# A change to a kernel

A Trainium2 kernel in raw Bass. Each change is traced through the code before it is run; then its result is given, and at the end why.

## The inputs

From the reference program:

~~~python
D_MODEL = 1024
BATCH = 1
SEQ = 256
DEPTH = 2
HEAD_DIM = 64
ROPE_THETA = 10000.0
NORM_EPS = 1e-6
NEG_INF = -1e30
D_FF = 4 * D_MODEL
Q_BLOCK = 128
MAX_POS_OFFSET = 4096
MLA_HEADS = 8
MLA_Q_RANK = 384
MLA_KV_RANK = 256
MLA_NOPE = 64
MLA_ROPE = 32
MLA_V = 64
DIL_CONFIGS = ((128, 1), (512, 4), (2048, 16))
DIL_GROUPS = len(DIL_CONFIGS)
DIL_HEADS = 4
DIFF_HEADS = 4
DIFF_DIM = 64
MOBA_HEADS = 8
MOBA_BLOCK = 256
MOBA_TOPK = 3
MOBA_Q_CHUNK = 32
N_EVEN = (DEPTH + 1) // 2
N_ODD = DEPTH // 2
EVEN_IN = MLA_Q_RANK + MLA_KV_RANK + MLA_ROPE + 3 * DIL_GROUPS * DIL_HEADS * HEAD_DIM
EVEN_OUT = MLA_HEADS * MLA_V + DIL_HEADS * HEAD_DIM
ODD_IN = 3 * DIFF_HEADS * 2 * DIFF_DIM + 3 * MOBA_HEADS * HEAD_DIM
ODD_OUT = DIFF_HEADS * 2 * DIFF_DIM + MOBA_HEADS * HEAD_DIM
GRID_W = 64
CTX_LEN = 256
N_EVEN_2 = (DEPTH + 1) // 2
N_ODD_2 = DEPTH // 2
C_HYENA = D_MODEL // 2
C_NA = D_MODEL - C_HYENA
NA_HEAD_DIM = 32
NA_HEADS = C_NA // NA_HEAD_DIM
NA_WIN_R = 8
def setup_inputs(seed=0):
    out = dict(first_inputs(seed))
    for name, value in second_inputs(seed + 1).items():
        if name != "x":
            out[name + "_2"] = value
    return out
def setup_inputs(seed=0):
    import zlib
    import numpy as np
    out = dict(_drawn_inputs(seed))
    spreads = {}
    factors = {'mla_q_lat_norm': 3.303,
     'mla_q_norm': 2.969,
     'mla_k_norm': 2.714,
     'dil_q_norm': 4.504,
     'dil_k_norm': 3.349,
     'diff_k_norm': 4.126,
     'moba_q_norm': 3.867,
     'moba_k_norm': 4.651,
     'hy_short_b_2': 2.991,
     'hy_f_freq_2': 4.273,
     'na_rpb_2': 8.479,
     'final_g_2': 8.3,
     'b_router_2': 2.951}
    for name, (base, spread) in spreads.items():
        noise = np.random.default_rng([zlib.crc32(name.encode()), seed]).standard_normal(out[name].shape)
        drawn = base * np.exp(spread * noise) if base else spread * noise
        out[name] = __import__('jax').numpy.asarray(drawn.astype(out[name].dtype))
    for name, factor in factors.items():
        out[name] = (out[name] * factor).astype(out[name].dtype)
    return out
~~~

## The kernel

This version passes the check below. Parts that the changes do not touch are left out, as marked.

~~~python
from contextlib import ExitStack
import numpy as np
import concourse.bass as bass
from concourse import mybir
F32 = mybir.dt.float32
I32 = mybir.dt.int32
ALU = mybir.AluOpType
ACT = mybir.ActivationFunctionType
X_AXIS = mybir.AxisListType.X
D = 1024
EPS = 1e-6
NEG = -1e30
SLOT = 4096
NSLOT = 4
TWO_PI = 6.283185307179586
MAGIC = 12582912.0
class Queue:
    def __init__(self, eng, sem, chain):
        self.eng, self.sem, self.chain = eng, sem, chain
        self.count = 0
        self.seen = {}
        self.last = None
    def need(self, tokens):
        for t in tokens:
            if t is None:
                continue
            if isinstance(t, list):
                self.need(t)
                continue
            sem, value = t
            if self.seen.get(id(sem), 0) < value:
                self.seen[id(sem)] = value
                self.eng.wait_ge(sem, value)
    def op(self, fn, *after, inc=True):
        if self.chain:
            self.need([self.last])
        self.need(after)
        ins = fn(self.eng)
        if inc:
            self.count += 1
            ins.then_inc(self.sem, 1)
            self.last = (self.sem, self.count)
        return self.last
    def dma(self, out, in_, sem, total, *after):
        self.need(after)
        self.eng.dma_start(out, in_).then_inc(sem, 16)
        return (sem, total)
class Buf:
    def __init__(self, ap):
        self.ap = ap
        self.free = []
# ... lines 52 to 77 left out
    def rows(time, which):
        fr = np.arange(256)[None, :]
        w = 2 * np.pi * ((time[:, None] * fr) % 512) / 512
        if which == "re":
            return np.cos(w)
        im = -np.sin(w)
        if which == "im":
            im[:, 0] = np.cos(np.pi * time)
        if which == "im0":
            im[:, 0] = 0.0
        return im
# ... lines 89 to 107 left out
def lay(inputs):
    rpb = np.asarray(inputs["na_rpb_2"])[0]
    r, c = np.arange(256) // 64, np.arange(256) % 64
    start = np.clip(c - 8, 0, 48)
    ok = (c[None, :] >= start[:, None]) & (c[None, :] < start[:, None] + 16)
    ri = r[None, :] - r[:, None] + 7
    ci = np.clip(c[None, :] - c[:, None] + 15, 0, 30)
    bias = np.where(ok[None], rpb[:, ri, ci], np.float32(NEG))
    w = np.asarray(inputs["w_router_2"])[0]
    return {"na_bias": np.ascontiguousarray(bias.transpose(1, 0, 2).reshape(256, 4096)),
            "router": np.ascontiguousarray(w.reshape(8, 128, 8).transpose(1, 0, 2).reshape(128, 64)),
            **pack_tables_2()}
def build(nc, a, dbg=None):
    ctx = ExitStack()
    with ctx:
        _build(nc, a, ctx, dbg or {})
def _build(nc, a, ctx, dbg):
    sbuf = ctx.enter_context(nc.sbuf_tensor("sbuf", [128, 52900], F32))
    psum = ctx.enter_context(nc.psum_tensor("psum", [128, 4096], F32))
    sem = lambda name: ctx.enter_context(nc.semaphore(name))
    S = Queue(nc.sync, sem("q_sp"), False)
    T = Queue(nc.tensor, sem("q_pe"), False)
    V = Queue(nc.vector, sem("q_dve"), True)
    A = Queue(nc.scalar, sem("q_act"), True)
    G = Queue(nc.gpsimd, sem("q_pool"), True)
    top = [0]
    def region(words):
        r = sbuf[:, top[0]:top[0] + words]
        top[0] += words
        return r
    def v3(ap, n):
        return ap.rearrange("p (a b) -> p a b", a=n)
    ring = [region(SLOT) for _ in range(NSLOT)]
    X = v3(region(2048), 2)
    XN = v3(region(2048), 2)
    HT = v3(region(2048), 8)
    grow_r = region(4096)
    GROW = [grow_r[:, 1024 * i:1024 * i + 1024] for i in range(4)]
    acc_r = region(2048)
    ACC = [Buf(acc_r[:, 512 * i:512 * i + 512]) for i in range(4)]
    IDENT = region(128)
    ONES = region(128)
    TRI = region(128)
    IOTA = region(128)
    MB_ = region(384)
    IB_ = region(64)
    TABS = region(1856)
    SM = region(800)
    ROWS = region(128)
    VC = region(128)
    sc = region(52900 - top[0])
    DMASK = sc[:, 0:768]
    small = [0]
    def tiny(words):
        r = SM[:, small[0]:small[0] + words]
        small[0] += words
        assert small[0] <= 800
        return r
    bank = [Buf(psum[:, 512 * i:512 * i + 512]) for i in range(8)]
    s_const, s_vec = sem("s_const"), sem("s_vec")
    n_const, n_vec = [0], [0]
    def const(dst, src):
        n_const[0] += 16
        A.dma(dst, src, s_const, n_const[0])
    SS = tiny(64)
    RS = tiny(64)
    INVF = tiny(32)
    LAM = tiny(8)
    MODC = [[tiny(8) for _ in range(4)] for _ in range(4)]
    CTXC = [tiny(8) for _ in range(2)]
    row_n = [0]
    row_zero = G.op(lambda e: e.memset(ROWS, 0.0))
    def rows_of(src, at=None):
        n, w = src.shape
        r = row_n[0] if at is None else at
        row_n[0] = r + n
        n_vec[0] += 16
        A.dma(ROWS[r:r + n, 0:w], src, s_vec, n_vec[0], row_zero)
        return VC[:, r:r + n]
# ... lines 187 to 189 left out
    CC = rows_of(fold(a["c_ctx_2"]))
    NW = [rows_of(fold(a[n][l])) for l in range(2) for n in ("norm_mix", "norm_mlp")]
    NW += [rows_of(fold(a["norm_g_2"][l, k])) for l in range(2) for k in range(2)]
    QLN = rows_of(fold(a["mla_q_lat_norm"][0]))
    KVLN = rows_of(fold(a["mla_kv_lat_norm"][0]))
    SUBLN = rows_of(fold(a["diff_subln"][0]))
    rows_of(a["positions"][0].rearrange("(k p) -> k p", p=128).bitcast(F32), 96)
    POS = VC[:, 96:98]
    FB1 = rows_of(a["hy_f_b1_2"])
    FB2 = rows_of(a["hy_f_b2_2"])
    FFREQ = rows_of(a["hy_f_freq_2"][0])
# ... lines 201 to 205 left out
    bank[0].free = [vecs]
# ... lines 207 to 222 left out
    MASKB = MB_.bitcast(BF16)
    IDB = IB_.bitcast(BF16)
    V.op(lambda e: e.tensor_copy(MASKB, DMASK), consts)
    maskb = V.op(lambda e: e.tensor_copy(IDB, IDENT))
    CAUSB = MASKB[:, 128:256]
# ... lines 228 to 230 left out
    class Tile:
        def __init__(self, i, nk, nn, ready):
            self.i, self.nk, self.nn, self.ready = i, nk, nn, ready
            self.ap = ring[i][:, 0:nk * nn].rearrange("p (k n) -> p k n", k=nk)
        def done(self, *tokens):
            ring_free[self.i] = list(tokens)
    def load(w, k0, nk, n0, nn):
        i = ring_n[0] % NSLOT
        use = ring_n[0] // NSLOT + 1
        ring_n[0] += 1
        t = Tile(i, nk, nn, (s_ring[i], 16 * use))
        src = w[k0 * 128:(k0 + nk) * 128, n0:n0 + nn].rearrange("(k p) n -> p k n", p=128)
        assert ring_free[i] is not None
        S.dma(t.ap, src, s_ring[i], 16 * use, ring_free[i])
        ring_free[i] = None
        return t
    silu1 = A.op(lambda e: e.activation(C1, C1, ACT.Silu), vecs)
    A.op(lambda e: e.activation(C2, C2, ACT.Silu), vecs)
    siluc = A.op(lambda e: e.activation(CC, CC, ACT.Silu), vecs)
    s_bias = [sem(f"s_bias{i}") for i in range(4)]
    acc_n = [0]
    grow_free = [[] for _ in range(4)]
    mod_ready = {}
    def seeded(bias):
        i = acc_n[0] % 4
        use = acc_n[0] // 4 + 1
        acc_n[0] += 1
        b = ACC[i]
        z = G.op(lambda e, b=b: e.memset(b.ap, 0.0), b.free)
        r = G.dma(b.ap[0:1, :], bias, s_bias[i], 16 * use, z)
        return b, r
    def accumulate(b, ready, t, col):
        for k in range(8):
            last = V.op(lambda e, k=k: e.scalar_tensor_tensor(
                out=b.ap, in0=t.ap[:, k, :], scalar=col[:, k:k + 1], in1=b.ap,
                op0=ALU.mult, op1=ALU.add), t.ready, ready, siluc)
        return last
    def to_columns(b, done, ps, dst, j, plus):
        for c in range(4):
            tok = T.op(lambda e: e.matmul(ps.ap[:, 128 * c:128 * c + 128], b.ap[:, 128 * c:128 * c + 128],
                                          ONES, start=True, stop=True), done, c_ones, ps.free, inc=(c == 3))
        b.free = [tok]
# ... lines 273 to 280 left out
        ps.free = [r]
        return r
    ADA = [("ada_w", "ada_b", 0), ("ada_w", "ada_b", 1), ("w_ada_2", "b_ada_2", 0), ("w_ada_2", "b_ada_2", 1)]
# ... lines 284 to 287 left out
        bias = a[bn][l:l + 1, 512 * j:512 * j + 512]
        b, ready = seeded(bias)
        done = accumulate(b, ready, t, C1 if layer < 2 else C2)
# ... lines 291 to 298 left out
        which, half = j // 2, j % 2
        b, done = accs[0]
# ... lines 301 to 316 left out
    def ada(n, upto=48):
        for _ in range(n):
            if ada_next[0] < upto:
                ada_start(*pending[ada_next[0]])
                ada_next[0] += 1
                if len(open_) > 1:
                    ada_end(*open_.pop(0), bank[7])
    def mod(layer, which):
        while len(mod_ready.get((layer, which), [])) < 2:
            if not open_:
                ada(1)
            ada_end(*open_.pop(0), bank[7])
        return mod_ready[(layer, which)]
    def rstd_of(ss, rs, n, *after):
        t = V.op(lambda e: e.tensor_scalar(ss, ss, 1.0 / n, EPS, ALU.mult, ALU.add), *after)
        t = A.op(lambda e: e.activation(ss, ss, ACT.Sqrt), t)
        return V.op(lambda e: e.reciprocal(rs, ss), t)
    def norm_rows(x, xn, d, *after):
        for b in range(2):
            t = A.op(lambda e, b=b: e.activation(xn[:, b, :], x[:, b, :], ACT.Square,
                                                 accum_out=SS[:, b:b + 1]), *after)
        t = rstd_of(SS[:, 0:2], RS[:, 0:2], d, t)
        for b in range(2):
            t = V.op(lambda e, b=b: e.tensor_scalar(xn[:, b, :], x[:, b, :], RS[:, b:b + 1], None,
                                                    ALU.mult), t)
        return t
    def turn(src, dst, nch, banks, mul, add, *after, rows=128):
        toks = []
        for c in range(0, nch, 2):
# ... lines 346 to 370 left out
    def modulated(layer, k, x_ready, ht_free, meanwhile=None):
        mod(layer, (1, 4)[k])
        t = norm_rows(X, XN, D, x_ready)
        if meanwhile:
            meanwhile()
        which = (0, 1) if k == 0 else (3, 4)
        return turn(lambda b, c: XN[:, b, 128 * c:128 * c + 128], HT, 8, [bank[0], bank[1]],
                    MODC[layer][2 * k + 1], MODC[layer][2 * k],
                    t, mod(layer, which[0]), mod(layer, which[1]), ht_free)
    evac_n = [0]
    def evacuate(out, ps, tok, *after):
        evac_n[0] += 1
        if evac_n[0] % 2:
            r = V.op(lambda e: e.tensor_copy(out, ps), tok, *after)
        else:
            r = A.op(lambda e: e.copy(out, ps), tok, *after)
        return r
    rot = [0]
    def rbank(lo=4, n=3):
        rot[0] += 1
        return bank[lo + rot[0] % n]
    def project(lhs, kc, w, n, put, after, between=None, lo=2, nb=5):
        per = SLOT // 512
        for n0 in range(0, n, 512):
# ... lines 395 to 409 left out
            if between:
                between(n0 // 512)
    def add_gated(row, mod_tok, b, n0, nn, ps, tok, tmp):
        r = V.op(lambda e: e.tensor_tensor(tmp[:, 0:nn], ps, row[:, n0:n0 + nn], ALU.mult), tok, mod_tok)
        r2 = V.op(lambda e: e.tensor_tensor(X[:, b, n0:n0 + nn], X[:, b, n0:n0 + nn], tmp[:, 0:nn],
                                            ALU.add), r)
        return r, r2
    def out_project(lhs, kc, w, layer, which, tmp, after, between=None):
        row_i = (2 * layer + (which == 5)) % 4
        row = GROW[row_i]
        for k0 in range(0, kc, 4):
# ... lines 421 to 438 left out
    TR = v3(TABS[:, 576:576 + 128], 2)
    COS = v3(TABS[:, 704:768], 2)
    SIN = v3(TABS[:, 768:832], 2)
    HALFPI = tiny(1)
    def sine(out, ang, tmp_n, tmp_r, quarter, *after):
        V.op(lambda e: e.tensor_scalar(tmp_n, ang, 1.0 / TWO_PI, 0.25 * quarter, ALU.mult, ALU.add), *after)
        V.op(lambda e: e.tensor_scalar(tmp_n, tmp_n, MAGIC, MAGIC, ALU.add, ALU.subtract))
# ... lines 446 to 459 left out
        V.op(lambda e, b=b: e.tensor_scalar(TR[:, b, 0:32], INVF, POS[:, b:b + 1], None, ALU.mult), consts)
# ... lines 461 to 465 left out
    rope = {}
    def rope_table(name, d, half, scale=None):
        w = wb[name]
        if scale:
# ... lines 470 to 472 left out
        tb = v3(TABS[:, tab_off[0]:tab_off[0] + 4 * half], 2)
# ... lines 474 to 488 left out
    def bc(ap, n, shape):
        return ap.unsqueeze(n).to_broadcast(shape)
    SQ_ = tiny(96)
    RQ_ = tiny(96)
    def stats(src, tmp, ss, *after):
        n, e_ = src.shape[1], src.shape[2]
        tv = tmp.ap[:, 0:n * e_].rearrange("p (n e) -> p n e", n=n)
        t = A.op(lambda e: e.activation(tv, src, ACT.Square), tmp.free, *after)
        t = V.op(lambda e: e.tensor_reduce(ss, tv, X_AXIS, ALU.add), t)
        tmp.free = [t]
        return t
    def rotate(E, src, rs, name, b, dr, t1, t2, *after):
        ta, tb, ready = rope[name]
        n, d = src.shape[1], src.shape[2]
# ... lines 503 to 512 left out
    ND = tiny(8)
    SUMS = tiny(8)
    def attention(jobs, P, PT, s_banks, t_banks, depth, between=None):
        n = len(jobs)
        st = [dict() for _ in jobs]
        def span(banks):
            f = bank.index(banks[0])
            return psum[:, 512 * f:512 * (f + len(banks))], [x for q in banks for x in q.free]
# ... lines 521 to 547 left out
        def two(i):
# ... lines 549 to 563 left out
            st[i]["r"] = r
        def three(i):
            j = jobs[i]
            if "pv" in j:
                toks = [st[q]["r"] for q in range(i + 1) if "r" in st[q]][-2:]
                t, r = j["pv"](toks)
                j["pt"][0].free = [t]
                if r:
                    ends.append(r)
# ... lines 573 to 582 left out
        return ends
    def head_rows(o_banks, h, per, dv, v, dst, both):
        r0 = dv * (h % per)
        ob = o_banks[(h // per) % len(o_banks)]
        def pv(pt, nkb):
            def f(toks):
                for kb in range(nkb):
                    q0 = 0 if (both or kb % 2 == 0) else 128
                    last = T.op(lambda e: e.matmul(ob.ap[r0:r0 + dv, q0:256], v(kb), pt[:, kb, q0:256],
                                                   start=(kb == 0), stop=(kb == nkb - 1)),
                                toks, ob.free, inc=(kb == nkb - 1))
                if h % per != per - 1:
                    return last, None
                r = evacuate(dst, ob.ap[:, 0:256], last)
                ob.free = [r]
                return last, r
            return f
        return pv
    def causal_jobs(qt, kt, pt, pv, after):
        out = []
        for b in range(2):
            w = 128 * (b + 1)
            out.append(dict(scores=[(qt(b), kt(w), 0, w, True, False), (IDB, CAUSB, 128 * b, 128, False, True)],
                            cols=w, blocks=[128 * k for k in range(b + 1)],
                            pt=(pt, v3(pt.ap, 2)[:, 0:b + 1, 128 * b:128 * b + 128]), after=after))
        out[1]["pv"] = pv(v3(pt.ap, 2), 2)
        return out
    hv = lambda ap, n: ap.rearrange("p (n e) -> p n e", n=n)
    dump_n = [0]
    dumps = []
    def dump(name, src, tok):
        if name in dbg:
            s_ = sem(f"s_d{len(dumps)}")
            dumps.append(S.dma(dbg[name], src, s_, 16, tok))
    ONEB = [[bank[i]] for i in range(8)]
    O = XN
    OT = HT
# ... lines 620 to 623 left out
    U = v3(sc[:, 0:6144], 2)
    KV = v3(sc[:, 6144:8192], 2)
    Q = v3(sc[:, 8192:9728], 2)
    QT = v3(sc[:, 9728:11776], 8)
    KT = v3(sc[:, 11776:13824], 8)
    QT2 = v3(sc[:, 13824:15360], 6)
    KT2 = v3(sc[:, 15360:16896], 6)
    TMP = [sc[:, 16896 + 384 * i:17280 + 384 * i] for i in range(4)]
    SQT = [Buf(sc[:, 18432 + 768 * i:19200 + 768 * i]) for i in range(2)]
    KF = U[:, :, 672:1440]
    LT = HT
# ... lines 635 to 637 left out
    lat = {}
    def put_u(b, n0, nn, ps, tok):
        r = evacuate(U[:, b, n0:n0 + nn], ps, tok)
        t_u.setdefault(n0, []).append(r)
        return r
# ... lines 643 to 664 left out
    DQ, DK, DV = 672, 672 + 768, 672 + 1536
    SD, RD = SQ_[:, 0:48], RQ_[:, 0:48]
# ... lines 667 to 678 left out
    qd, kvd = [], []
    def put_q(b, n0, nn, ps, tok):
        r = A.op(lambda e: e.copy(Q[:, b, n0:n0 + nn], ps), tok)
        qd.append(r)
        return r
    def put_kv(b, n0, nn, ps, tok):
        r = A.op(lambda e: e.copy(KV[:, b, n0:n0 + nn], ps), tok)
        kvd.append(r)
        return r
# ... lines 688 to 697 left out
    SM_, RM_ = SQ_[:, 48:80], RQ_[:, 48:80]
    SQM = [Buf(U[:, i, 0:384]) for i in range(2)]
    for x in SQM:
        x.free = [lat_turned]
    prep, mp = [], {}
    def k_parts(b, E):
        def f():
            cp = (lambda o, i, *w: A.op(lambda e: e.copy(o, i), *w)) if E is A else \
                 (lambda o, i, *w: G.op(lambda e: e.tensor_copy(o, i), *w))
            cp(hv(KF[:, b, :], 8)[:, :, 0:64], hv(KV[:, b, :], 8)[:, :, 0:64], kvd, dturned)
            mp[("kf", b)] = cp(hv(KF[:, b, :], 8)[:, :, 64:96], bc(U[:, b, 640:672], 1, [128, 8, 32]), u_done)
        return f
    def mla_stats(b, isk, h0):
        def f():
            src = (KF if isk else Q)[:, b, 96 * h0:96 * h0 + 384]
            i = 16 * b + 8 * isk + h0
            mp["s"] = stats(hv(src, 4), SQM[h0 // 4], SM_[:, i:i + 4], mp[("kf", b)], qd)
        return f
    def mla_rstd():
        mp["rs"] = rstd_of(SM_, RM_, 96, mp["s"])
    def mla_rotate(b, isk, h0):
        def f():
            src = (KF if isk else Q)[:, b, 96 * h0:96 * h0 + 384]
            i = 16 * b + 8 * isk + h0
            mp[(isk, b)] = rotate(V if b == 0 else G, hv(src, 4), RM_[:, i:i + 4], "mla_k_norm" if isk else "mla_q_norm",
                                  b, 32, TMP[2 * b], TMP[2 * b + 1], mp["rs"])
        return f
# ... lines 725 to 728 left out
    def some(i):
        for _ in range(3):
            if prep:
                prep.pop(0)()
    xnf = XN.rearrange("p a b -> p (a b)")
    P = [Buf(U[:, i, 1440:2208]) for i in range(2)]
    PT = [Buf(xnf[:, 0:1536]), Buf(sc[:, 18432:19968])]
    for x in P:
        x.free = [dturned]
    PT[0].free = [in_done]
    PT[1].free = SQT[0].free + SQT[1].free
    OB = [bank[6], bank[7]]
# ... lines 741 to 770 left out
    P = [Buf(sc[:, 16896 + 256 * i:17152 + 256 * i]) for i in range(4)]
    PT = [Buf(xnf[:, 512 * i:512 * i + 512]) for i in range(2)]
    for x in P:
        x.free = [mp[(1, 0)], mp[(1, 1)]]
    for x in PT:
        x.free = [dil_end]
# ... lines 777 to 783 left out
    xt = out_project(out_lhs, 6, a["even_w_out"][0], 0, 2, sc[:, 8192:8704], ot, between=lambda j: ada(1))
    dump("d_x0", X, xt)
    HID = v3(sc[:, 0:8192], 32)
    def mlp(l, layer, xt, tmp, upto, aside=None):
        ht = modulated(layer, 1, xt, (T.sem, T.count))
        hid = []
        tb = [Buf(tmp[:, 512 * i:512 * i + 512]) for i in range(2)]
# ... lines 791 to 815 left out
    xt = mlp(0, 0, xt, sc[:, 8192:9216], 34)
# ... lines 817 to 824 left out
    AT = [v3(sc[:, 6144 + 1024 * i:7168 + 1024 * i], 4) for i in range(4)]
    TMP = [sc[:, 10240 + 512 * i:10752 + 512 * i] for i in range(4)]
    P = [Buf(sc[:, 12288 + 256 * i:12544 + 256 * i]) for i in range(4)]
    PT = [Buf(sc[:, 13312 + 512 * i:13824 + 512 * i]) for i in range(2)]
    SQT = [Buf(sc[:, 14336 + 512 * i:14848 + 512 * i]) for i in range(2)]
    LV = sc[:, 15360:15616]
    bases = ((0, "diff_q_norm"), (512, "diff_k_norm"), (1536, "moba_q_norm"), (2048, "moba_k_norm"))
    for x in SQT:
        x.free = [(T.sem, T.count)]
    t_u = {}
    heads_ready = {}
    tt = [[] for _ in range(4)]
    def put_u1(b, n0, nn, ps, tok):
        r = evacuate(U[:, b, n0:n0 + nn], ps, tok)
        t_u.setdefault(n0, []).append(r)
        return r
    def heads(i):
        base, name = bases[i]
        ss, rs = SQ_[:, 16 * i:16 * i + 16], RQ_[:, 16 * i:16 * i + 16]
        for b in range(2):
            t = stats(hv(U[:, b, base:base + 512], 8), SQT[b], ss[:, 8 * b:8 * b + 8], t_u[base])
        t = rstd_of(ss, rs, 64, t)
        for b, E in ((0, V), (1, G)):
            heads_ready[(i, b)] = rotate(E, hv(U[:, b, base:base + 512], 8), rs[:, 8 * b:8 * b + 8], name, b, 64,
                                         TMP[2 * b], TMP[2 * b + 1], t)
    def turn_heads(i, banks):
        base = bases[i][0]
        tt[i] += turn(lambda b, c: U[:, b, base + 128 * c:base + 128 * c + 128], AT[i], 4, banks, None, None,
                      heads_ready[(i, 0)], heads_ready[(i, 1)])
# ... lines 854 to 878 left out
    SUBF = tiny(4)
# ... lines 880 to 882 left out
    def mix0(p, pa, sm, tok):
        first["p"], first["pa"] = p, pa
        first["t"] = G.op(lambda e: e.tensor_scalar(pa, pa, sm, None, ALU.mult), tok)
        return first["t"]
    def mix1(p, pa, sm, tok):
        V.op(lambda e: e.tensor_tensor(sm, sm, LAM[:, 2:3], ALU.mult), tok)
        t = V.op(lambda e: e.scalar_tensor_tensor(out=pa, in0=pa, scalar=sm, in1=first["pa"], op0=ALU.mult,
                                                  op1=ALU.add), first["t"])
        first["p"].free = [t]
        return t
    o_done = []
    def diff_pv(h, pt):
        def f(toks):
            ob = OB[h % 2]
            for b in range(2):
                for kb in range(b + 1):
                    last = T.op(lambda e: e.matmul(ob.ap[:, 128 * b:128 * b + 128], pt[:, kb, 128 * b:128 * b + 128],
                                                   U[:, kb, 1024 + 128 * h:1152 + 128 * h],
                                                   start=(kb == 0), stop=(kb == b)), toks, ob.free, t_u[1024],
                                inc=(b == 1 and kb == 1))
            r = evacuate(O[:, :, 128 * h:128 * h + 128], v3(ob.ap[:, 0:256], 2), last)
            ob.free = [r]
            o_done.append(r)
            return last, None
# ... lines 907 to 946 left out
    xt = out_project(out_lhs, 8, a["odd_w_out"][0], 1, 2, TMP[0], t1_ + t2_, between=lambda j: ada(1, 40))
    dump("d_x2", X, xt)
    VC2 = tiny(64)
    KH = v3(sc[:, 15236:20356], 5)
    ROWS2 = sc[:, 14464:14592]
    FW = sc[0:64, 9216:9600]
    H1 = sc[0:64, 9600:9856]
    TN = sc[0:64, 9856:10112]
    TA = sc[0:64, 10112:10368]
    W3 = sc[0:64, 10368:12416]
    WIN = v3(sc[:, 12416:13440], 2)
    NI = v3(sc[:, 13440:14464], 2)
    SW = [VC2[:, 12 * i:12 * i + 12] for i in range(3)]
    SB = VC2[:, 36:48]
    s_v2, s_f, s_f2, s_f3 = sem("s_v2"), sem("s_f"), sem("s_f2"), sem("s_f3")
    fil = {}
    def sine_layer(ps, b, i, tok):
        t = V.op(lambda e: e.tensor_scalar(TA, ps.ap[0:64, 0:256], b[0:64, 0:1], FFREQ[0:64, i:i + 1],
                                           ALU.add, ALU.mult), tok, vecs)
        ps.free = [t]
        return sine(H1, TA, TN, H1, 0, t)
# ... lines 968 to 991 left out
    xt = mlp(1, 1, xt, sc[:, 8192:9216], 46, aside=filters)
    dump("d_x3", X, xt)
    HR = sc[:, 0:4096].rearrange("p (b o s c) -> p b o s c", b=2, o=2, s=2)
    AB = sc[:, 4096:6144]
    CX = v3(sc[:, 6168:8216], 2)
    HTC = v3(sc[:, 11288:13336], 8)
# ... lines 998 to 1012 left out
        used = (V.sem, V.count)
# ... lines 1014 to 1051 left out
    UQ = v3(sc[:, 0:3072], 2)
    ZT = v3(sc[:, 3072:6168], 12)
    ZC = v3(sc[:, 6168:9240], 12)
    KVC = v3(sc[:, 9240:11288], 2)
# ... lines 1056 to 1100 left out
    HZ = sc[:, 3072:6144].rearrange("p (b n) -> p b n", b=2)
    hz = []
    for b in range(2):
        for c4 in range(3):
# ... lines 1105 to 1112 left out
    QA = v3(sc[:, 11288:12312], 4)
    KA_ = v3(sc[:, 12312:13336], 4)
    KC = v3(sc[:, 13336:14360], 4)
    P = [Buf(sc[:, 6168 + 512 * i:6680 + 512 * i]) for i in range(4)]
    TM = v3(sc[:, 8216:9240], 2)
    PT = [Buf(XN[:, i, :]) for i in range(2)]
    pe_now = (T.sem, T.count)
    for x in P + PT:
        x.free = [pe_now]
# ... lines 1122 to 1126 left out
    YF = lambda m: UQ[:, m // 2, 512 * (m % 2):512 * (m % 2) + 512]
    SKIP = [KVC[:, o, 0:512] for o in range(2)]
    for o in range(2):
        sk = A.dma(SKIP[o], a["hy_skip_2"][0, o].partition_broadcast(128), s_f, 64 + 16 * o, [(T.sem, T.count)])
    turned = (T.sem, T.count)
# ... lines 1132 to 1164 left out
            conv["ready"] = V.op(lambda e: e.tensor_tensor(dst, TM[:, b, :], HZ[:, b, 512 * (o + 1):512 * (o + 2)],
                                                           ALU.mult), conv["tf"])
# ... lines 1167 to 1173 left out
    def convolve(i):
        seq[0] += 1
        if seq[0] % 4 == 0 and steps:
            steps.pop(0)()
    bts, jobs = [], []
    for half in range(2):
# ... lines 1180 to 1204 left out
    xt = out_project(out_lhs, 8, a["w_mix_out_2"][0], 2, 2, sc[:, 6168:6680], tot + na_done)
    dump("d_x4", X, xt)
    ada(4)
    def gated_hidden(lhs_ready, rhs, w1, w3, ncols, width, dst, tb, banks1, banks3, free, per_tile=None):
        out = []
        i = 0
        per = 512 // width
        for n0 in range(0, ncols, 512):
            nn = min(512, ncols - n0)
            t1, t3 = load(w1, 0, 8, n0, nn), load(w3, 0, 8, n0, nn)
            for c0 in range(0, nn // 128, per):
                p1, p3 = bank[banks1[i % len(banks1)]], bank[banks3[i % len(banks3)]]
                for t, ps in ((t1, p1), (t3, p3)):
                    for c in range(per):
                        for k in range(8):
                            last = T.op(lambda e: e.matmul(
                                ps.ap[:, width * c:width * c + width],
                                t.ap[:, k, 128 * (c0 + c):128 * (c0 + c) + 128], rhs[:, k, :],
                                start=(k == 0), stop=(k == 7)), t.ready, ps.free, lhs_ready,
                                inc=(c == per - 1 and k == 7))
                    if t is t1:
                        q = tb[i % 2]
                        s_ = A.op(lambda e: e.activation(q.ap, ps.ap, ACT.Silu), last, q.free)
                        ps.free = [s_]
                j = n0 // 128 + c0
                r = V.op(lambda e: e.tensor_tensor(dst[:, j:j + per, :], v3(q.ap, per), v3(p3.ap, per), ALU.mult),
                         s_, last, free)
                q.free = [r]
                p3.free = [r]
                out.append(r)
                i += 1
            t1.done(last)
            t3.done(last)
            if per_tile:
                per_tile(n0 // 512)
        return out
    ht = modulated(2, 1, xt, (T.sem, T.count))
    HF = v3(sc[:, 0:5632], 22)
    tb = [Buf(sc[:, 5632 + 512 * i:6144 + 512 * i]) for i in range(2)]
    hid = gated_hidden(ht, HT, a["ffn_w1_2"][0], a["ffn_w3_2"][0], 2816, 256, HF, tb, (4, 6), (5, 3), [],
                       per_tile=lambda j: ada(1))
    xt = out_project(lambda k, b: HF[:, k, 128 * b:128 * b + 128], 22, a["ffn_w2_2"][0], 2, 5,
                     sc[:, 5632:6144], hid, between=lambda j: ada(1))
# ... lines 1248 to 1251 left out
    ZF = sc[:, 0:4096].rearrange("p (b g n) -> p b g n", b=2, g=4)
# ... lines 1253 to 1262 left out
    YT = v3(sc[:, 4096:6144], 8)
    yt = []
    for m2 in range(4):
        ps = rbank(2, 5)
        for i in range(2):
            m = 2 * m2 + i
            g, d0 = m // 2, 128 * (m % 2)
            for b in range(2):
                T.op(lambda e: e.matmul(ps.ap[:, 256 * i:256 * i + 256], ZF[:, b, g, d0:d0 + 128], cs.ap[:, b, 0:256],
                                        start=(b == 0), stop=False), zf, ps.free, inc=False)
                t = T.op(lambda e: e.matmul(ps.ap[:, 256 * i:256 * i + 256], ZF[:, b, g, 256 + d0:384 + d0],
                                            cs.ap[:, b, 512:768], start=False, stop=(b == 1)), inc=(b == 1))
        r = evacuate(YT[:, 2 * m2:2 * m2 + 2, :], v3(ps.ap, 2), t)
        ps.free = [r]
        yt.append(r)
    cs.done(t)
    xt = out_project(lambda k, b: YT[:, k, 128 * b:128 * b + 128], 8, a["w_fourier_2"][0], 3, 2,
                     sc[:, 6144:6656], yt)
    dump("d_x6", X, xt)
    ht = modulated(3, 1, xt, (T.sem, T.count))
    g2 = mod(3, 5)
    RW = v3(sc[:, 6656:6720], 8)
    BR = sc[:, 6720:6728]
    HS = [v3(sc[:, 1024 * i:1024 * i + 1024], 8) for i in range(2)]
    HM = v3(sc[:, 2048:5632], 28)
    tb = [Buf(sc[:, 5632 + 512 * i:6144 + 512 * i]) for i in range(2)]
    YS = sc[:, 6656:7680]
    AM = v3(sc[:, 7680:9728], 2)
    PM = [v3(sc[:, 9728 + 256 * i:9984 + 256 * i], 2) for i in range(2)]
    PG = v3(sc[:, 10240:10496], 2)
    GE = [Buf(sc[:, 10496 + 256 * i:10752 + 256 * i]) for i in range(2)]
    FG = sc[:, 11008:12032]
    rs_ = [v3(sc[:, 12032 + 16 * i:12048 + 16 * i], 2) for i in range(8)]
    LG, EQ, SCO, OH1, OH2, MASK, GATE, POSN = rs_
    MXS = sc[:, 12160:12176]
    DESC = sc[:, 12176:12184]
    CNT = sc[:, 12184:12192]
    FLAG = sc[0:1, 12192:12193].bitcast(I32)
    ZP = v3(sc[:, 12194:12210], 2)
    s_r = sem("s_router")
    rl = A.dma(sc[:, 6656:6720], a["router"], s_r, 16, xt)
    rl = A.dma(BR, a["b_router_2"][0].partition_broadcast(128), s_r, 32)
    rl = A.dma(FG, a["final_g_2"].partition_broadcast(128), s_r, 48)
    ps = bank[2]
    for b in range(2):
        for k in range(8):
            t = T.op(lambda e: e.matmul(ps.ap[:, 8 * b:8 * b + 8], HT[:, k, 128 * b:128 * b + 128], RW[:, k, :],
                                        start=(k == 0), stop=(k == 7)), ht, rl, ps.free, inc=(k == 7))
    t = V.op(lambda e: e.tensor_tensor(LG, v3(ps.ap[:, 0:16], 2), bc(BR, 1, [128, 2, 8]), ALU.add), t, rl)
    ps.free = [t]
    V.op(lambda e: e.tensor_scalar(DESC, IOTA[:, 0:8], -1.0, 8.0, ALU.mult, ALU.add), consts)
    wide = [128, 2, 8]
    for i, oh in enumerate((OH1, OH2)):
        mx, m2 = MXS[:, 2 * i:2 * i + 2], MXS[:, 4:6]
        V.op(lambda e: e.tensor_reduce(mx, LG, X_AXIS, ALU.max))
# ... lines 1318 to 1331 left out
    ps = bank[3]
# ... lines 1333 to 1335 left out
    mm(ps.ap[:, 8:16], TRI, MASK[:, 1, :], True, False, False)
    mm(ps.ap[:, 8:16], ONES, MASK[:, 0, :], False, True, False)
    mm(ps.ap[:, 16:24], ONES, MASK[:, 0, :], True, False, False)
    tp = mm(ps.ap[:, 16:24], ONES, MASK[:, 1, :], False, True, True)
    V.op(lambda e: e.tensor_copy(POSN, v3(ps.ap[:, 0:16], 2)), tp)
    V.op(lambda e: e.tensor_copy(CNT, ps.ap[:, 16:24]))
    ps.free = [V.last]
    V.op(lambda e: e.tensor_reduce(MXS[:, 12:13], CNT, X_AXIS, ALU.max))
    V.op(lambda e: e.tensor_scalar(MXS[:, 13:14], MXS[:, 12:13], 128.0, None, ALU.is_gt))
    flag = V.op(lambda e: e.tensor_copy(FLAG, MXS[0:1, 13:14]))
    hs_free = [[flag], [flag]]
    pm_free = [[], []]
    ys_free, hm_free = [[]], [[]]
    am_set = [False]
    def pick(e_):
        i = e_ % 2
        for b in range(2):
            V.op(lambda e: e.tensor_scalar(PM[i][:, b, :], IOTA, POSN[:, b, e_:e_ + 1], MASK[:, b, e_:e_ + 1],
                                           ALU.is_equal, ALU.mult), pm_free[i])
            pm = V.op(lambda e: e.tensor_scalar(PG[:, b, :], PM[i][:, b, :], GATE[:, b, e_:e_ + 1], None, ALU.mult),
                      (T.sem, T.count))
        out = []
        for c4 in range(2):
            ps = bank[2 + c4]
            for c in range(4):
                for b in range(2):
                    t = T.op(lambda e: e.matmul(ps.ap[:, 128 * c:128 * c + 128],
                                                XN[:, b, 128 * (4 * c4 + c):128 * (4 * c4 + c) + 128], PM[i][:, b, :],
                                                start=(b == 0), stop=(b == 1)), pm, ps.free, inc=(c == 3 and b == 1))
            for c in range(4):
                k = 4 * c4 + c
                o, p_ = HS[i][:, k, :], ps.ap[:, 128 * c:128 * c + 128]
                s_, a_ = MODC[3][3][:, k:k + 1], MODC[3][2][:, k:k + 1]
                if c4:
                    r = V.op(lambda e: e.tensor_scalar(o, p_, s_, a_, ALU.mult, ALU.add), t, hs_free[i])
                else:
                    r = A.op(lambda e: e.activation(o, p_, ACT.Identity, bias=a_, scale=s_), t, hs_free[i],
                             mod(3, 4), mod(3, 3))
            ps.free = [r]
            out.append(r)
        pm_free[i] = [t]
        ps = bank[2]
        g = GE[i]
        for b in range(2):
            t = T.op(lambda e: e.transpose(ps.ap[:, 128 * b:128 * b + 128], PG[:, b, :], IDENT), pm, ps.free,
                     inc=(b == 1))
        r = V.op(lambda e: e.tensor_copy(g.ap, ps.ap[:, 0:256]), t, g.free)
        ps.free = [r]
        return out, r
    def scatter(e_, ge_ready, ys):
        g = GE[e_ % 2]
        for b in range(2):
            for h in range(2):
                ps = bank[2 + h]
                t = T.op(lambda e: e.matmul(ps.ap, g.ap[:, 128 * b:128 * b + 128], YS[:, 512 * h:512 * h + 512],
                                            start=True, stop=True), ge_ready, ys, ps.free)
                dst = AM[:, b, 512 * h:512 * h + 512]
                if not am_set[0]:
                    r = V.op(lambda e: e.tensor_copy(dst, ps.ap), t)
                else:
                    r = V.op(lambda e: e.tensor_tensor(dst, dst, ps.ap, ALU.add), t)
                ps.free = [r]
        am_set[0] = True
        ys_free[0] = [t]
        g.free = [t]
    def experts():
        late = None
        nxt = pick(0)
        for e_ in range(8):
            hs, ge = nxt
            def hook(j, late=late):
                if j == 0 and late:
                    scatter(*late)
            hid = gated_hidden(hs, HS[e_ % 2], a["moe_w1_2"][0, e_], a["moe_w3_2"][0, e_], 3584, 128, HM, tb,
                               (4, 6), (5, 7), hm_free[0], per_tile=hook)
            hs_free[e_ % 2] = [(T.sem, T.count)]
            if e_ < 7:
                nxt = pick(e_ + 1)
            for k0 in range(0, 28, 4):
                t = load(a["moe_w2_2"][0, e_], k0, 4, 0, 1024)
                for h in range(2):
                    for k in range(4):
                        last = T.op(lambda e: e.matmul(bank[h].ap, HM[:, k0 + k, :], t.ap[:, k, 512 * h:512 * h + 512],
                                                       start=(k0 + k == 0), stop=(k0 + k == 27)),
                                    t.ready, bank[h].free, hid, inc=(k == 3))
                    if k0 == 24:
                        r = evacuate(YS[:, 512 * h:512 * h + 512], bank[h].ap, last, ys_free[0])
                        bank[h].free = [r]
                        late_y = (late_y + [r]) if h else [r]
                t.done(last)
            hm_free[0] = [last]
            late = (e_, ge, late_y)
        scatter(*late)
    experts()
    regs = nc.alloc_registers("over", [q.eng.engine for q in (S, T, V, A)])
    for q in (V, A, T, S):
        q.need([flag, (V.sem, V.count)])
        q.eng.reg_load(regs[q.eng.engine], FLAG)
    with nc.If_cmp(regs, 0, "IS_NE"):
        V.op(lambda e: e.tensor_scalar(POSN, POSN, -128.0, None, ALU.add))
        experts()
        V.need([V.last])
    V = Queue(nc.vector, sem("q_dve_end"), True)
    A = Queue(nc.scalar, sem("q_act_end"), True)
    row = GROW[3]
    for b in range(2):
        V.op(lambda e: e.tensor_tensor(AM[:, b, :], AM[:, b, :], row, ALU.mult), g2)
        t = V.op(lambda e: e.tensor_tensor(X[:, b, :], X[:, b, :], AM[:, b, :], ALU.add))
    for b in range(2):
        t = A.op(lambda e: e.activation(XN[:, b, :], X[:, b, :], ACT.Square, accum_out=SS[:, b:b + 1]), t)
# ... lines 1446 to 1455 left out
_SKIP = ("na_rpb_2", "w_router_2", "positions")
def kernel(**inputs):
# ... lines 1458 to 1466 left out
    for name, v in arrays.items():
        a[name] = nc.dram_tensor(f"in_{name}", v.shape, _mybir.dt.from_np(v.dtype), kind="ExternalInput").ap()
    a["out"] = nc.dram_tensor("out_0", (1, 256, 1024), _mybir.dt.float32, kind="ExternalOutput").ap()
# ... lines 1470 to 1473 left out
~~~

## The check

Each version is built for the chip and then run in the instruction-level simulator with its race detector on. The run must end, and the outputs must be finite and agree with the reference within bounds. A version can fail by a data race, a semaphore race, a deadlock, NaN or inf, wrong values, a read of memory that it has not written, or a refusal by the build. The simulator fills memory that was never written with NaN and refuses most reads of bytes that still belong to an earlier tile.

## Change 1, to the kernel above

~~~diff
--- before.py
+++ after.py
@@ -122,7 +122,13 @@
     with ctx:
         _build(nc, a, ctx, dbg or {})
 def _build(nc, a, ctx, dbg):
-    sbuf = ctx.enter_context(nc.sbuf_tensor("sbuf", [128, 52900], F32))
+    twin = {}
+    def memory(name, words):
+        with nc.sbuf_tensor(name + "_r", [128, words], mybir.dt.float32r) as r:
+            twin[name] = r
+        return ctx.enter_context(nc.sbuf_tensor(name, [128, words], F32))
+    def rounded(view):
+        return bass.AP(tensor=twin[view.tensor.name], offset=view.offset, ap=view.ap)
     psum = ctx.enter_context(nc.psum_tensor("psum", [128, 4096], F32))
     sem = lambda name: ctx.enter_context(nc.semaphore(name))
     S = Queue(nc.sync, sem("q_sp"), False)
@@ -131,13 +137,15 @@
     A = Queue(nc.scalar, sem("q_act"), True)
     G = Queue(nc.gpsimd, sem("q_pool"), True)
     top = [0]
+    SC = 20356
     def region(words):
         r = sbuf[:, top[0]:top[0] + words]
         top[0] += words
         return r
     def v3(ap, n):
         return ap.rearrange("p (a b) -> p a b", a=n)
-    ring = [region(SLOT) for _ in range(NSLOT)]
+    ring = [memory(f"ring{i}", SLOT)[:, :] for i in range(NSLOT)]
+    sbuf = memory("sbuf", 52900 - NSLOT * SLOT - SC)
     X = v3(region(2048), 2)
     XN = v3(region(2048), 2)
     HT = v3(region(2048), 8)
@@ -155,7 +163,7 @@
     SM = region(800)
     ROWS = region(128)
     VC = region(128)
-    sc = region(52900 - top[0])
+    sc = memory("sc", SC)[:, :]
     DMASK = sc[:, 0:768]
     small = [0]
     def tiny(words):
@@ -244,6 +252,43 @@
         S.dma(t.ap, src, s_ring[i], 16 * use, ring_free[i])
         ring_free[i] = None
         return t
+    class Stream:
+        def __init__(self, descs, hi, piece):
+            self.descs, self.hi, self.words = list(descs), hi, piece
+            self.n = 0
+            self.ready = []
+            self.cut = []
+            self.tile = None
+            self.ahead(len(hi))
+        def ahead(self, count):
+            for _ in range(count):
+                if not self.cut:
+                    if not self.descs:
+                        return
+                    t = load(*self.descs.pop(0))
+                    per = self.words // t.nn
+                    self.cut = [(t, k, min(per, t.nk - k)) for k in range(0, t.nk, per)]
+                t, k, nk = self.cut.pop(0)
+                h = self.hi[self.n % len(self.hi)]
+                self.n += 1
+                src = t.ap[:, k:k + nk, :]
+                hi = v3(h.ap[:, 0:nk * t.nn], nk)
+                r = A.op(lambda e: e.copy(rounded(hi), src), t.ready, h.free)
+                h.free = None
+                r = V.op(lambda e: e.tensor_tensor(rounded(src), src, rounded(hi), ALU.subtract), r)
+                self.ready.append((t, k, nk, rounded(hi), rounded(src), r, h))
+        def piece(self):
+            return self.ready.pop(0)
+        def used(self, p, token):
+            t, k, nk, _, _, _, h = p
+            h.free = [token]
+            if k + nk == t.nk:
+                t.done(token)
+            self.ahead(1)
+    def three(out, l, r, start, stop, *after, inc=False):
+        T.op(lambda e: e.matmul(out, l[0], r[0], start=start, stop=False), *after, inc=False)
+        T.op(lambda e: e.matmul(out, l[0], r[1], start=False, stop=False), inc=False)
+        return T.op(lambda e: e.matmul(out, l[1], r[0], start=False, stop=stop), inc=inc)
     silu1 = A.op(lambda e: e.activation(C1, C1, ACT.Silu), vecs)
     A.op(lambda e: e.activation(C2, C2, ACT.Silu), vecs)
     siluc = A.op(lambda e: e.activation(CC, CC, ACT.Silu), vecs)
@@ -1281,26 +1326,26 @@
     dump("d_x6", X, xt)
     ht = modulated(3, 1, xt, (T.sem, T.count))
     g2 = mod(3, 5)
-    RW = v3(sc[:, 6656:6720], 8)
-    BR = sc[:, 6720:6728]
-    HS = [v3(sc[:, 1024 * i:1024 * i + 1024], 8) for i in range(2)]
-    HM = v3(sc[:, 2048:5632], 28)
-    tb = [Buf(sc[:, 5632 + 512 * i:6144 + 512 * i]) for i in range(2)]
-    YS = sc[:, 6656:7680]
-    AM = v3(sc[:, 7680:9728], 2)
-    PM = [v3(sc[:, 9728 + 256 * i:9984 + 256 * i], 2) for i in range(2)]
-    PG = v3(sc[:, 10240:10496], 2)
-    GE = [Buf(sc[:, 10496 + 256 * i:10752 + 256 * i]) for i in range(2)]
-    FG = sc[:, 11008:12032]
-    rs_ = [v3(sc[:, 12032 + 16 * i:12048 + 16 * i], 2) for i in range(8)]
+    RW = v3(sc[:, 0:64], 8)
+    BR = sc[:, 64:72]
+    HS = [[v3(sc[:, 1024 * (2 * i + j):1024 * (2 * i + j) + 1024], 8) for j in range(2)] for i in range(2)]
+    HM = [v3(sc[:, 4096 + 3584 * i:7680 + 3584 * i], 28) for i in range(2)]
+    tb = [Buf(sc[:, 11264 + 512 * i:11776 + 512 * i]) for i in range(2)]
+    hb = [Buf(sc[:, 12288 + 512 * i:12800 + 512 * i]) for i in range(2)]
+    AM = v3(sc[:, 13312:15360], 2)
+    GE = [Buf(sc[:, 15600 + 256 * i:15856 + 256 * i]) for i in range(2)]
+    FG, YS = GROW[0], GROW[1]
+    PM = [v3(GROW[2][:, 256 * i:256 * i + 256], 2) for i in range(2)]
+    PG = v3(GROW[2][:, 512:768], 2)
+    HI = [Buf(x) for x in (sc[:, 16112:18160], sc[:, 18160:20208], HT.rearrange("p a b -> p (a b)"), acc_r)]
+    rs_ = [v3(sc[:, 15360 + 16 * i:15376 + 16 * i], 2) for i in range(8)]
     LG, EQ, SCO, OH1, OH2, MASK, GATE, POSN = rs_
-    MXS = sc[:, 12160:12176]
-    DESC = sc[:, 12176:12184]
-    CNT = sc[:, 12184:12192]
-    FLAG = sc[0:1, 12192:12193].bitcast(I32)
-    ZP = v3(sc[:, 12194:12210], 2)
+    MXS = sc[:, 15488:15504]
+    DESC = sc[:, 15504:15512]
+    CNT = sc[:, 15512:15520]
+    FLAG = sc[0:1, 15520:15521].bitcast(I32)
     s_r = sem("s_router")
-    rl = A.dma(sc[:, 6656:6720], a["router"], s_r, 16, xt)
+    rl = A.dma(sc[:, 0:64], a["router"], s_r, 16, xt)
     rl = A.dma(BR, a["b_router_2"][0].partition_broadcast(128), s_r, 32)
     rl = A.dma(FG, a["final_g_2"].partition_broadcast(128), s_r, 48)
     ps = bank[2]
@@ -1346,15 +1391,19 @@
     hs_free = [[flag], [flag]]
     pm_free = [[], []]
     ys_free, hm_free = [[]], [[]]
+    pg_free = [[]]
     am_set = [False]
+    for h in HI:
+        h.free = [(T.sem, T.count), (V.sem, V.count), (A.sem, A.count)]
     def pick(e_):
         i = e_ % 2
         for b in range(2):
             V.op(lambda e: e.tensor_scalar(PM[i][:, b, :], IOTA, POSN[:, b, e_:e_ + 1], MASK[:, b, e_:e_ + 1],
                                            ALU.is_equal, ALU.mult), pm_free[i])
             pm = V.op(lambda e: e.tensor_scalar(PG[:, b, :], PM[i][:, b, :], GATE[:, b, e_:e_ + 1], None, ALU.mult),
-                      (T.sem, T.count))
+                      pg_free[0])
         out = []
+        HF_ = v3(GROW[1], 8)
         for c4 in range(2):
             ps = bank[2 + c4]
             for c in range(4):
@@ -1364,21 +1413,26 @@
                                                 start=(b == 0), stop=(b == 1)), pm, ps.free, inc=(c == 3 and b == 1))
             for c in range(4):
                 k = 4 * c4 + c
-                o, p_ = HS[i][:, k, :], ps.ap[:, 128 * c:128 * c + 128]
+                o, p_ = HF_[:, k, :], ps.ap[:, 128 * c:128 * c + 128]
                 s_, a_ = MODC[3][3][:, k:k + 1], MODC[3][2][:, k:k + 1]
                 if c4:
-                    r = V.op(lambda e: e.tensor_scalar(o, p_, s_, a_, ALU.mult, ALU.add), t, hs_free[i])
+                    r = V.op(lambda e: e.tensor_scalar(o, p_, s_, a_, ALU.mult, ALU.add), t, ys_free[0])
                 else:
-                    r = A.op(lambda e: e.activation(o, p_, ACT.Identity, bias=a_, scale=s_), t, hs_free[i],
+                    r = A.op(lambda e: e.activation(o, p_, ACT.Identity, bias=a_, scale=s_), t, ys_free[0],
                              mod(3, 4), mod(3, 3))
             ps.free = [r]
-            out.append(r)
+            hi, lo = (HS[i][j][:, 4 * c4:4 * c4 + 4, :] for j in range(2))
+            f = HF_[:, 4 * c4:4 * c4 + 4, :]
+            r = A.op(lambda e: e.copy(rounded(hi), f), r, hs_free[i])
+            out.append(V.op(lambda e: e.tensor_tensor(rounded(lo), f, rounded(hi), ALU.subtract), r))
+        ys_free[0] = [V.last]
         pm_free[i] = [t]
         ps = bank[2]
         g = GE[i]
         for b in range(2):
             t = T.op(lambda e: e.transpose(ps.ap[:, 128 * b:128 * b + 128], PG[:, b, :], IDENT), pm, ps.free,
                      inc=(b == 1))
+        pg_free[0] = [t]
         r = V.op(lambda e: e.tensor_copy(g.ap, ps.ap[:, 0:256]), t, g.free)
         ps.free = [r]
         return out, r
@@ -1399,30 +1453,73 @@
         ys_free[0] = [t]
         g.free = [t]
     def experts():
+        descs = []
+        for e_ in range(8):
+            for j in range(7):
+                descs += [(a[w][0, e_], 0, 8, 512 * j, 512) for w in ("moe_w1_2", "moe_w3_2")]
+            descs += [(a["moe_w2_2"][0, e_], k0, 4, 0, 1024) for k0 in range(0, 28, 4)]
+        stream = Stream(descs, HI, 2048)
         late = None
         nxt = pick(0)
+        n = 0
         for e_ in range(8):
             hs, ge = nxt
-            def hook(j, late=late):
-                if j == 0 and late:
-                    scatter(*late)
-            hid = gated_hidden(hs, HS[e_ % 2], a["moe_w1_2"][0, e_], a["moe_w3_2"][0, e_], 3584, 128, HM, tb,
-                               (4, 6), (5, 7), hm_free[0], per_tile=hook)
-            hs_free[e_ % 2] = [(T.sem, T.count)]
+            i = e_ % 2
+            xs = lambda k: (rounded(HS[i][0][:, k, :]), rounded(HS[i][1][:, k, :]))
+            turned, waiting = [], None
+            def finish(j, q, r):
+                ps = bank[2 + j % 2]
+                for c in range(4):
+                    t = T.op(lambda e: e.transpose(ps.ap[:, 128 * c:128 * c + 128], q.ap[:, 128 * c:128 * c + 128], IDENT),
+                             r, ps.free, inc=(c == 3))
+                q.free = [t]
+                hi, lo = (HM[m][:, 4 * j:4 * j + 4, :] for m in range(2))
+                t = A.op(lambda e: e.copy(rounded(hi), v3(ps.ap, 4)), t, hm_free[0])
+                t = V.op(lambda e: e.tensor_tensor(rounded(lo), v3(ps.ap, 4), rounded(hi), ALU.subtract), t)
+                ps.free = [t]
+                turned.append(t)
+            for j in range(7):
+                pair = (bank[4 + 2 * (n % 2)], bank[5 + 2 * (n % 2)])
+                q, hq = tb[n % 2], hb[n % 2]
+                n += 1
+                for m, ps in enumerate(pair):
+                    for half in range(2):
+                        p = stream.piece()
+                        for k in range(p[2]):
+                            last = three(ps.ap, xs(p[1] + k), (p[3][:, k, :], p[4][:, k, :]), p[1] + k == 0,
+                                         p[1] + k == 7, p[5], ps.free, hs, inc=(k == p[2] - 1))
+                        stream.used(p, last)
+                    if m == 0:
+                        s_ = A.op(lambda e: e.activation(q.ap, ps.ap, ACT.Silu), last, q.free)
+                        ps.free = [s_]
+                        if waiting:
+                            finish(*waiting)
+                            waiting = None
+                        if j == 0 and late:
+                            scatter(*late)
+                r = V.op(lambda e: e.tensor_tensor(hq.ap, q.ap, ps.ap, ALU.mult), s_, last, hq.free)
+                q.free = [r]
+                ps.free = [r]
+                waiting = (j, hq, r)
+            hs_free[i] = [last]
             if e_ < 7:
                 nxt = pick(e_ + 1)
+            finish(*waiting)
             for k0 in range(0, 28, 4):
-                t = load(a["moe_w2_2"][0, e_], k0, 4, 0, 1024)
-                for h in range(2):
-                    for k in range(4):
-                        last = T.op(lambda e: e.matmul(bank[h].ap, HM[:, k0 + k, :], t.ap[:, k, 512 * h:512 * h + 512],
-                                                       start=(k0 + k == 0), stop=(k0 + k == 27)),
-                                    t.ready, bank[h].free, hid, inc=(k == 3))
-                    if k0 == 24:
-                        r = evacuate(YS[:, 512 * h:512 * h + 512], bank[h].ap, last, ys_free[0])
-                        bank[h].free = [r]
-                        late_y = (late_y + [r]) if h else [r]
-                t.done(last)
+                for half in range(2):
+                    p = stream.piece()
+                    for k in range(p[2]):
+                        kk = k0 + p[1] + k
+                        for h in range(2):
+                            last = three(bank[h].ap, (rounded(HM[0][:, kk, :]), rounded(HM[1][:, kk, :])),
+                                         (p[3][:, k, 512 * h:512 * h + 512], p[4][:, k, 512 * h:512 * h + 512]),
+                                         kk == 0, kk == 27, p[5], bank[h].free, turned, inc=(k == p[2] - 1 and h == 1))
+                    stream.used(p, last)
+            late_y = []
+            for h in range(2):
+                r = evacuate(YS[:, 512 * h:512 * h + 512], bank[h].ap, last, ys_free[0])
+                bank[h].free = [r]
+                late_y.append(r)
             hm_free[0] = [last]
             late = (e_, ge, late_y)
         scatter(*late)
@@ -1433,6 +1530,8 @@
         q.eng.reg_load(regs[q.eng.engine], FLAG)
     with nc.If_cmp(regs, 0, "IS_NE"):
         V.op(lambda e: e.tensor_scalar(POSN, POSN, -128.0, None, ALU.add))
+        for h in HI:
+            h.free = [(T.sem, T.count)]
         experts()
         V.need([V.last])
     V = Queue(nc.vector, sem("q_dve_end"), True)
~~~

### Trace

1. Hunks in order.
- `memory`/`rounded`: each SBUF tensor gets a float32r twin; `rounded` builds an AP on the twin.
- `SC = 20356`; the four ring slots, `sbuf` and `sc` become separate tensors.
- `Stream` splits weight tiles into hi (`HI`) and lo (in place); `three` issues three matmuls.
- New layout: `HS`, `HM` as hi/lo pairs, `tb`, `hb`, `AM`, `GE`, `rs_` moved; `FG`, `YS`, `PM`, `PG` on `GROW[0..2]`; `HI` on sc, `HT`, `acc_r`; `RW`, `BR` at sc 0:72.
- `pick`: new `pg_free`, staging `HF_` on `GROW[1]`, waits on `ys_free`.
- `experts`: rewritten with `finish`, banks 4-7, 2-3, 0-1.
- `If_cmp` body resets `h.free`.

2. Space. The new `sbuf` has 52900 − 16384 − 20356 = 16160 words. Its regions: 3×2048 + 4096 + 2048 = 12288; 4×128 = 512; 384 + 64 + 1856 + 800 + 128 + 128 = 3360; total 16160, exact. The old `sc` was 52900 − 32544 = 20356 words, matching `KH` ending at 20356. The sum stays 211600 bytes, against about 212992 usable (208 KiB). Each twin is released before its F32 tensor is allocated, so it adds nothing at peak. Whether the twin lands on the same address is allocator behaviour that the code does not print.

3. Layout of `sc`. HS 0:4096, HM 4096:11264, tb to 12288, hb to 13312, AM to 15360, rs_ to 15488, FLAG 15520, GE 15600:16112, HI[0..1] 16112:20208. These are disjoint. `RW`/`BR` overlap `HS[0][0]`; the first write there waits `hs_free` = `flag`, a V token chained after `LG`, which waits on the router matmuls. That overlap is ordered.

4. `FG` on `GROW[0]`. The DMA issues on A after `A.dma(..., xt)` waited on `xt`. Under `row_i = (2*layer + (which == 5)) % 4`, row 0 last serves layer 2, which 2, earlier than `xt`. Writers of `GROW` are in ada_end, left out.

5. Stream counts. A w1 tile has nk 8, nn 512: per = 4, two pieces. A w2 tile has nk 4, nn 1024: per = 2, two pieces. Each piece is 2048 words, the size of a `HI` buffer. Four pieces ahead hold two ring slots; the third load takes a slot freed by earlier code. `used(p0)` sets `HI[0].free` and `ahead(1)` takes `hi[4 % 4]`, so `h.free` is never None at use. Per expert 28 + 14 = 42 pieces, matching the loops. The DMA waits `ring_free` = last matmul on the tile's second piece, which waited the V subtracts. Closed.

6. `inc=False` tokens. In `three`, `last` is fresh only at `k == p[2]-1` (and `h == 1`), the value that `used` and the Silu receive. MATMULs complete in program order per the Trainium skill's TensorE page, so that token covers the piece.

7. Banks 4-7. j = 0 uses banks 4, 5; j = 1 uses 6, 7. `start` holds at k = 0 only. Output is `[128 tokens, 512]`, one bank. Silu waits `last, q.free`; the mult waits `s_, last, hq.free`. `hb[0]` is rewritten at j = 2, after `finish(0)` set `q.free` during j = 1. Ordered.

8. `finish`. Transposes wait `r, ps.free` on bank 2 or 3. A copies PSUM to hi; the V subtract reads the same bank only after `t`, so no ScalarE and VectorE overlap. `hm_free[0]` is the previous expert's last w2 matmul; the lo write chains from the hi write. One PSUM input per V instruction. Closed.

9. `GROW[1]` as both `HF_` and `YS`. Sequence for expert 0: `pick(0)`, j-loop, `pick(1)` sets `ys_free = [V.last]`, `finish(6)`, w2 loop, `evacuate(YS, ..., ys_free[0])`. That token follows both subtracts, each waiting its A copy, so all `HF_` reads are done. In expert 1 at j = 0, `scatter` reads `YS` after `late_y` and sets `ys_free = [t]`; `pick(2)` writes `HF_` after that token. `pick(e+1)` always comes after `scatter(e-1)` and before the evacuation of expert e, so `YS` is never overwritten unread. For expert 7 there is no pick, and `ys_free` is scatter(6)'s token. In `pick(0)`, `ys_free` is empty: the writes wait `t`, a matmul after `pm`, chained on V after `xt`, which covers the last gating read of row 1.

10. Engines in `pick`. For c4 = 0, A evacuates bank 2, then copies. For c4 = 1, `r` is the fourth chained V write and the A copy waits for it. `hs_free[i] = [last]` covers all matmul reads of HS[i]. The removed `(T.sem, T.count)` wait guarded `PG`; `pg_free` holds the transposes' token instead. `pick(0)` writes `PM`, `PG` on `GROW[2]`, the row for layer 3, which 2, read by `add_gated` on V before `xt`. Ordered.

11. `HI[2]` is `HT`, `HI[3]` is `acc_r`. Their first writes wait the current T, V, A counts, covering the router matmuls. `acc_r` is also written by G memsets and G DMAs in `seeded`; these were consumed by `accumulate`, and `g2 = mod(3, 5)` finishes the last ada item. A leftover `ada` after this point is not printed.

12. `hs_free` initial `flag` for HS[1] at sc 2048:4096, and HM at 4096 onward, overlap `ZF` and `YT`, read by matmuls before `xt`. The A copy into HM has `hm_free` empty but waits transposes far downstream of `xt`.

13. Deadlock. In-order waits: `used` queues an A copy waiting the piece just issued, then Silu waiting the same `last`. `finish` transposes wait an earlier V mult. Each wait names an instruction issued earlier in program order, so no cycle forms outside the branch. Inside the branch, `h.free` is reset to the T count and `FLAG` decides at run time whether it executes.

14. Names. The ring DMA writes `ring{i}` in F32; the subtract reads `src` under that name and writes the twin; matmuls read only twins written by A or V. `HS`, `HM` and `HI` twins are each written before being read. The next DMA writes the F32 name again, ordered by `ring_free`. All elements are 4 bytes, so alignment holds. On float32r as an A or V output the Trainium skill does not say; it remains an open build risk, as does reading a released twin. A dropped lo·lo product is small.

15. Tail. The first `experts()` call's writes of `AM` are complete on V at `q.need([flag, (V.sem, V.count)])`, and the branch's, if it runs, at `V.need([V.last])`; `row = GROW[3]` is untouched; `FG` readers are left out, and its DMA was awaited through `rl` at 48.

16. Weighing. No certain fault was found. Possible ones, in order met: a build refusal of the float32r outputs or released twins, a simulator objection to twin aliasing, then an unseen `GROW` writer. The riskiest printed access is the shared `GROW[1]`, closed by `ys_free[0] = [V.last]` in `pick` and `ys_free[0] = [t]` in `scatter`. The version is expected to pass.

Verdict before the run: it passes the check (chance of passing: 57 in 100).

### Result

The version passed the check.

## Why change 1 passed

A near version read memory that it had not written, or went out of bounds:

~~~text
RuntimeError: Attempt to read data for sbuf tensor sc (id: 17) accessed memory that's potentially conflicting with
  - sc_r (line 127, 
~~~

From that version to this one:

~~~diff
--- before.py
+++ after.py
@@ -276,5 +276,5 @@
                 r = A.op(lambda e: e.copy(rounded(hi), src), t.ready, h.free)
                 h.free = None
-                r = V.op(lambda e: e.tensor_tensor(rounded(src), src, hi, ALU.subtract), r)
+                r = V.op(lambda e: e.tensor_tensor(rounded(src), src, rounded(hi), ALU.subtract), r)
                 self.ready.append((t, k, nk, rounded(hi), rounded(src), r, h))
         def piece(self):
@@ -1425,5 +1425,5 @@
             f = HF_[:, 4 * c4:4 * c4 + 4, :]
             r = A.op(lambda e: e.copy(rounded(hi), f), r, hs_free[i])
-            out.append(V.op(lambda e: e.tensor_tensor(rounded(lo), f, hi, ALU.subtract), r))
+            out.append(V.op(lambda e: e.tensor_tensor(rounded(lo), f, rounded(hi), ALU.subtract), r))
         ys_free[0] = [V.last]
         pm_free[i] = [t]
@@ -1476,5 +1476,5 @@
                 hi, lo = (HM[m][:, 4 * j:4 * j + 4, :] for m in range(2))
                 t = A.op(lambda e: e.copy(rounded(hi), v3(ps.ap, 4)), t, hm_free[0])
-                t = V.op(lambda e: e.tensor_tensor(rounded(lo), v3(ps.ap, 4), hi, ALU.subtract), t)
+                t = V.op(lambda e: e.tensor_tensor(rounded(lo), v3(ps.ap, 4), rounded(hi), ALU.subtract), t)
                 ps.free = [t]
                 turned.append(t)
~~~

The easiest place to break was the float32r twin. `rounded(view)` addresses the bytes of `sc` under a second name, `sc_r`. The deciding rule comes from the message and the check's statement: most reads under one tensor name of bytes last written under the other are refused.

In all three splits, ScalarE writes `e.copy(rounded(hi), ...)`. The VectorE subtract that follows has `rounded(hi)` as its second input, so writer and reader share a name. `three` also receives only `rounded` operands.

The near version passed plain `hi` in those three subtracts. That read tensor `sc` over bytes just written as `sc_r`, which is the pair in the message. The message names no instruction. The first refused read was likely the subtract in `Stream.ahead` on `HI[0]`, `sc[:, 16112:18160]`, since `Stream(descs, HI, 2048)` is built before `pick(0)`. `HS` and `HM` also lie in `sc`, so the other two subtracts had the same mismatch; a fix of only one was not run.

The near version had no ordering fault there, because each subtract waits on the copy's token. Its refusal is therefore likely a matter of the checker's naming; the chip was not run.

The in-place `src` read stays legal because the ring DMA rewrites the slot under the F32 name before each use, after waiting on `ring_free[i]`.

The trace in hindsight. Step 7 is false for odd experts: `n` runs on across experts, seven steps each, so there j = 0 uses banks 6 and 7 with `hb[1]`; the waits that it names still hold. Step 14 decided the case by matching writer and reader names on the twins. It never quoted the `rounded(hi)` input of the subtracts, and step 16 named `GROW[1]` as the riskiest access instead.

The pass settles steps 14 and 16's doubts for the build and the simulator: float32r outputs on ScalarE and VectorE, and use of a released twin, are accepted. The near version's message shows that `sc_r` overlaps `sc`, which step 2 left to the unprinted allocator.

Steps 4 and 11 rested on the left-out `ada_end` and `ada_start`. Steps 4, 9 and 10 assumed that `xt` from the partly left-out `out_project` follows the gating reads. Step 15 rested on unseen `FG` readers.

To carry over. When a change aliases SBUF bytes under a second tensor name, such as a float32r twin, check every operand that reads those bytes, second inputs included, against the name used by the last write.
